# A change to a kernel

A Trainium2 kernel in raw Bass. Each change is traced through the code before it is run; then its result is given, and at the end why.

## The inputs

From the reference program:

~~~python
D_MODEL = 1024
BATCH = 1
SEQ = 1024
DEPTH = 1
DEC_BATCH = 1
DEC_SEQ = 1024
PAST_LEN = 128
N_HEADS_A = 8
HEAD_DIM_A = 64
DILATED_CONFIGS = ((128, 1), (512, 4), (2048, 16))
N_HEADS_B = 8
Q_LORA_RANK = 256
KV_LORA_RANK = 128
QK_NOPE_DIM = 64
QK_ROPE_DIM = 32
V_HEAD_DIM = 64
WIDTH_A = N_HEADS_A * HEAD_DIM_A
WIDTH_B = N_HEADS_B * V_HEAD_DIM
MIX_WIDTH = WIDTH_A + WIDTH_B
IN_PROJ_WIDTH = 3 * WIDTH_A + Q_LORA_RANK + KV_LORA_RANK + QK_ROPE_DIM
D_FF = 2816
CONV_WIDTH = 3
ROPE_THETA = 10000.0
EPS = 1e-6
Q_BLOCK = 128
NEG = -1e30
kernel_name = "hymba_dilated_mla_convffn_encoder"
_drawn_inputs = setup_inputs
def setup_inputs(seed: int = 0) -> dict:
    key = jax.random.key(seed)
    ks = jax.random.split(key, 20)
    f32 = jnp.float32
    def w(k, shape, fan_in):
        return jax.random.normal(k, shape, f32) * (fan_in ** -0.5)
    def gain(k, shape):
        return 1.0 + 0.1 * jax.random.normal(k, shape, f32)
    return {
        "x_prompt": jax.random.normal(ks[0], (BATCH, SEQ, D_MODEL), f32),
        "x_sample": jax.random.normal(ks[1], (DEC_BATCH, DEC_SEQ, D_MODEL), f32),
        "g_attn": gain(ks[2], (DEPTH, D_MODEL)),
        "w_in": w(ks[3], (DEPTH, D_MODEL, IN_PROJ_WIDTH), D_MODEL),
        "g_q_lora": gain(ks[4], (DEPTH, Q_LORA_RANK)),
        "w_uq": w(ks[5], (DEPTH, Q_LORA_RANK, N_HEADS_B * (QK_NOPE_DIM + QK_ROPE_DIM)), Q_LORA_RANK),
        "g_kv_lora": gain(ks[6], (DEPTH, KV_LORA_RANK)),
        "w_ukv": w(ks[7], (DEPTH, KV_LORA_RANK, N_HEADS_B * (QK_NOPE_DIM + V_HEAD_DIM)), KV_LORA_RANK),
        "g_out_a": gain(ks[8], (DEPTH, WIDTH_A)),
        "g_out_b": gain(ks[9], (DEPTH, WIDTH_B)),
        "w_o": w(ks[10], (DEPTH, MIX_WIDTH, D_MODEL), MIX_WIDTH),
        "g_ffn": gain(ks[11], (DEPTH, D_MODEL)),
        "w_up": w(ks[12], (DEPTH, D_MODEL, 2 * D_FF), D_MODEL),
        "w_conv": w(ks[13], (DEPTH, CONV_WIDTH, 2 * D_FF), CONV_WIDTH),
        "b_conv": 0.02 * jax.random.normal(ks[14], (DEPTH, 2 * D_FF), f32),
        "w_down": w(ks[15], (DEPTH, D_FF, D_MODEL), D_FF),
        "g_final": gain(ks[16], (D_MODEL,)),
    }
def setup_inputs(seed=0):
    import zlib
    import numpy as np
    out = dict(_drawn_inputs(seed))
    spreads = {}
    factors = {'b_conv': 5.052}
    for name, (base, spread) in spreads.items():
        noise = np.random.default_rng([zlib.crc32(name.encode()), seed]).standard_normal(out[name].shape)
        drawn = base * np.exp(spread * noise) if base else spread * noise
        out[name] = __import__('jax').numpy.asarray(drawn.astype(out[name].dtype))
    for name, factor in factors.items():
        out[name] = (out[name] * factor).astype(out[name].dtype)
    return out
~~~

## The kernel

This version passes the check below. Parts that the changes do not touch are left out, as marked.

~~~python
from contextlib import ExitStack
import concourse.bass as bass
from concourse import mybir
ALU = mybir.AluOpType
ACT = mybir.ActivationFunctionType
AXX = mybir.AxisListType.X
F32 = mybir.dt.float32
F32R = mybir.dt.float32r
BF16 = mybir.dt.bfloat16
P = 128
N_SEQ = 2
S = 1024
D = 1024
NT = S // P
NK = D // P
HEADS = 8
HA = 64
ROT = 32
HB = HA + ROT
WA = HEADS * HA
# ... lines 21 to 24 left out
COL = 256
# ... lines 26 to 30 left out
U_C, U_QK, U_V = 2, 4, 2
U_IN = U_C + U_QK + U_V
# ... lines 33 to 42 left out
ONE = 1
def encoder_kernel(nc: bass.Bass, x_seqs, g_attn, w_in, g_q, w_uq, g_kv, w_ukv, g_out, w_o, g_ffn,
                   w_up, conv_wb, w_down, g_final, ident, stack_ident, cos_a, sin_a, cos_b, sin_b,
                   log_count, out):
    with ExitStack() as ctx:
        used = set()
        def place(name, shape, dt, offset_kb):
            return nc.alloc_sbuf_tensor_at(name, shape, dt, offset=BASE + int(offset_kb * 1024))
# ... lines 51 to 53 left out
        R_O, R_C, R_Q, R_X, R_REST = 3.5, 35.5, 67.5, 131.5, 195.5
# ... lines 55 to 81 left out
        xt = [place(f"xt{i}", [P, D], F32, R_REST + 4 * i) for i in range(2)]
        at_hi = place("at_hi", [P, NK, S], F32R, R_X)
        at_lo = place("at_lo", [P, NK, S], F32R, R_X + 32)
        gin = place("gin", [P, D], F32, R_REST + 8)
# ... lines 86 to 97 left out
        logc = place("logc", [P, MASK_W], F32, R_Q + 56)
        st_a = dict(q=place("stqa", [P, NT, P], F32, R_REST), k=place("stka", [P, NT, P], F32, R_REST + 4),
                    v=place("stva", [P, NT, HA], F32, R_C + 29.75))
        ot_a = place("ot_a", [P, 2 * P], F32, R_C + 25)
        v2_a = [place(f"v2a{i}", [P, NT, P], F32R, R_Q + 48 + 4 * i) for i in range(2)]
        pr_a = [place(f"pr_a{i}", [P, S], F32, R_X + 56 + 4 * i) for i in range(2)]
        qh = [place(f"qh{i}", [P, S], F32R, R_Q + 32 + 16 * i) for i in range(2)]
        ql = [place(f"ql{i}", [P, S], F32R, R_Q + 36 + 16 * i) for i in range(2)]
        kh = [place(f"kh{i}", [P, S], F32R, R_Q + 40 + 16 * i) for i in range(2)]
        kl = [place(f"kl{i}", [P, S], F32R, R_Q + 44 + 16 * i) for i in range(2)]
        st_b = dict(q=place("stqb", [P, NT, HB], F32, R_REST), k=place("stkb", [P, NT, HB], F32, R_REST + 3),
                    v=place("stvb", [P, NT, HA], F32, R_REST + 6))
        ot_b = place("ot_b", [P, 2 * P], F32, R_C + 15)
        v2_b = [place(f"v2b{i}", [P, NT, P], F32R, R_C + 16 + 4 * i) for i in range(2)]
        pr_b = [place(f"pr_b{i}", [P, S], F32, R_C + 24 + 4 * i) for i in range(2)]
        qb = place("qb", [P, NT, HEADS * HB], F32, R_X)
        kb = place("kb", [P, NT, HEADS * HB], F32, R_X + 24)
        vb = place("vb", [P, NT, WA], F32, R_X + 48)
        NUQ, NUKV = HEADS * HB, HEADS * 2 * HA
        uq_hi = place("uq_hi", [P, 2, NUQ], F32R, R_Q)
        uq_lo = place("uq_lo", [P, 2, NUQ], F32R, R_Q + 6)
        ukv_hi = place("ukv_hi", [P, NUKV], F32R, R_Q + 12)
# ... lines 120 to 127 stand in the diff
        wo_hi = [place(f"wo_hi{i}", [P, NK, COL], F32R, R_X + 32 + 16 * i) for i in range(2)]
        wo_lo = [place(f"wo_lo{i}", [P, NK, COL], F32R, R_X + 40 + 16 * i) for i in range(2)]
        wost = place("wost", [P, NK, COL], F32, R_REST)
# ... lines 131 to 143 left out
        gfin = place("gfin", [P, D], F32, R_O + 20)
        junk3 = place("junk3", [P, D], BF16, R_O + 24)
        pair = [ctx.enter_context(nc.psum_tensor(f"pair{i}", [P, 2 * 512], F32)) for i in range(4)]
# ... lines 147 to 152 left out
        s_ss, s_std, s_rs, s_xn = sem("squares_summed"), sem("rms_ready"), sem("rrms_ready"), sem("tile_normalised")
# ... lines 154 to 157 left out
        s_bw, s_bhi, s_blo = sem("b_weights_landed"), sem("b_weights_hi"), sem("b_weights_lo")
        s_bmm, s_bea, s_bed = sem("b_product_ready"), sem("b_evicted_by_act"), sem("b_evicted_by_dve")
# ... lines 160 to 164 left out
        s_mi, s_mihi, s_mid = sem("misc_bank_filled"), sem("misc_hi_split"), sem("misc_bank_free")
        s_vhi, s_vlo = sem("v_hi_split"), sem("v_lo_split")
        s_x1 = [sem(f"residual_landed{i}") for i in range(3)]
        s_og, s_gf2 = sem("output_gain_landed"), sem("mlp_gain_landed")
# ... lines 169 to 179 left out
        def await_(eng, semaphore, value):
            eng.wait_ge(semaphore, value)
            eng.sem_inc(s_passed, 1)
        def begin(eng, s, ph):
            eng.wait_ge(s_phase, s * (PHASES * ENGINES) + (ph * ENGINES + ONE))
# ... lines 185 to 188 left out
        FIRST = 7
# ... lines 190 to 201 left out
        def _(sp):
# ... lines 203 to 222 left out
            def load_first(row):
                sp.dma_start(xt[0][:], x_v[row]).then_inc(s_x[0], 16)
                sp.dma_start(gin[:], g_attn.partition_broadcast(P)).then_inc(s_gin, 16)
            def load_input_weights(row):
                sp.dma_start(wst[:], w_in_v[:, :, 3 * WA:3 * WA + RQ]).then_inc(s_wst, 16)
                sp.dma_start(xt[1][:], x_v[row + 1]).then_inc(s_x[1], 16)
# ... lines 229 to 236 left out
            with sp.Fori(0, N_SEQ) as s:
                await_(sp, s_out, s * (16 * NT) + ONE)
                sp.dma_start(glora[:, 0:RQ], g_q.partition_broadcast(P)).then_inc(s_inw, 16)
                sp.dma_start(glora[:, RQ:RC], g_kv.partition_broadcast(P)).then_inc(s_inw, 16)
                for t in range(2, NT):
                    await_(sp, s_tr, s * (3 * NT) + t - 1)
                    sp.dma_start(xt[t % 2][:], x_v[s * NT + t]).then_inc(s_x[t % 2], 16)
                    if t in (2, 4, 6):
                        u = t // 2
                        await_(sp, s_wlo, s * U_ALL + u)
                        if u == 1:
                            sp.dma_start(wst[:, :, 0:KV_COLS], w_in_v[:, :, 3 * WA + RQ:3 * WA + RC + ROT]).then_inc(s_wst, 16)
                        else:
                            sp.dma_start(wst[:], w_in_v[:, :, (u - 2) * COL:(u - 1) * COL]).then_inc(s_wst, 16)
                with sp.Fori(2, U_QK + U_V) as j:
                    await_(sp, s_wlo, s * U_ALL + j + U_C)
                    sp.dma_start(wst[:], w_in_v[:, :, bass.ds(j * COL, COL)]).then_inc(s_wst, 16)
                for i, n in enumerate("qkv"):
                    await_(sp, s_evd, s * EV_SEQ + (2 * (i + 1) if i < 2 else 2 * i + 1) * NT + EV_CREDIT)
# ... lines 256 to 259 left out
                def attention(mixer, src_q, src_k, src_v, dst, width):
                    n0 = s * (2 * HEADS) + mixer * HEADS
                    srcs = dict(q=(src_q, width), k=(src_k, width), v=(src_v, HA))
                    if mixer == 0:
                        await_(sp, s_mi, n0 * 8 + 4)
                    for n in "qk":
                        stage(1, srcs[n][0], dst, srcs[n][1], n)
                    if mixer == 0:
                        await_(sp, s_vlo, n0 + 1)
                    stage(1, srcs["v"][0], dst, srcs["v"][1], "v")
                    with sp.Fori(0, HEADS - 2) as h:
                        n = n0 + h
                        await_(sp, s_mi, n * 8 + (FIRST - 1))
                        stage(h + 2, srcs["q"][0], dst, srcs["q"][1], "q")
                        await_(sp, s_vlo, n + 2)
                        stage(h + 2, srcs["v"][0], dst, srcs["v"][1], "v")
                        await_(sp, s_mi, n * 8 + (FIRST + 1))
                        stage(h + 2, srcs["k"][0], dst, srcs["k"][1], "k")
                def heads_landed(mixer):
                    for n, k in (("q", 32), ("k", 32), ("v", 16)):
                        await_(sp, s_st[n], (s * (2 * HEADS) + (mixer + 1) * HEADS) * k)
# ... lines 281 to 291 left out
                for i in range(3):
                    sp.dma_start(x1[:, i, :], x_v[s * NT + i]).then_inc(s_x1[i], 16)
                sp.dma_start(gout[:], g_out.partition_broadcast(P)).then_inc(s_og, 16)
                attention(1, qb, kb, vb, st_b, HB)
                heads_landed(1)
                await_(sp, s_mi, (s * (2 * HEADS) + (2 * HEADS - 1)) * 8 + (FIRST - 3))
                await_(sp, s_vlo, s * (2 * HEADS) + 2 * HEADS)
                sp.dma_start(wost[:], w_o_v[:, :, 0:COL]).then_inc(s_wst, 16)
# ... lines 300 to 302 left out
                for i in range(3, NT):
                    sp.dma_start(x1[:, i, :], x_v[s * NT + i]).then_inc(s_x1[i % 3], 16)
                with sp.Fori(1, U_O) as j:
                    await_(sp, s_wlo, s * U_ALL + j + U_IN)
                    sp.dma_start(wost[:], w_o_v[:, :, bass.ds(j * COL, COL)]).then_inc(s_wst, 16)
                def slot_free(u):
                    await_(sp, s_ulo, s * (6 * NCH) + u - 2)
# ... lines 310 to 317 left out
                await_(sp, s_xn, s * (4 * NT) + 2 * NT)
# ... lines 319 to 326 left out
                sp.dma_start(gfin[:], g_final.partition_broadcast(P)).then_inc(s_gf, 16)
                with sp.Fori(0, NCH - 1) as c:
                    for k, what in enumerate(("u0", "d0", "d1", "u1", "u2", "u3")):
                        slot_free(c * 6 + 4 + k)
                        if what[0] == "u":
                            b = int(what[1])
                            load_up(b, c + 1, (4 + k) % 3)
                            await_(sp, s_cv, (s * NCH + c) * 4 + b + 1)
# ... lines 335 to 339 left out
                    slot_free(6 * NCH - 2 + f)
                    load_down(f, NCH - 1, (6 * NCH - 2 + f) % 3)
# ... lines 342 to 348 stand in the diff
            for t in range(2):
                sp.wait_ge(s_x[t], 16 * (N_SEQ * NT // 2 + 1))
# ... lines 351 to 354 left out
        def _(pe):
# ... lines 356 to 372 left out
            with pe.Fori(0, N_SEQ) as s:
                def c_transposed(tc):
                    pe.wait_ge(s_cn, s * NT + tc + 1)
                    if tc >= 1:
                        pe.wait_ge(s_clo, s * NT + tc)
                    for k in range(3):
# ... lines 379 to 385 stand in the diff
                    if t + 1 < NT:
                        pe.wait_ge(s_xn, s * (4 * NT) + t + 2)
                        transpose_tile(xt[(t + 1) % 2], pair[2])
# ... lines 389 to 396 left out
                with pe.Fori(0, (U_QK + U_V) // 2) as j:
                    for e in range(2):
                        pe.wait_ge(s_wlo, s * U_ALL + j * 2 + U_C + e + 1)
                        for t in range(NT):
                            if e == 0 and t == 0:
# ... lines 402 to 409 stand in the diff
                        for k in range(4):
                            tile = src[:, 4 * (r % 2) + k, 0:P] if src is st_a["q"] or src is st_a["k"] else src[:, 4 * (r % 2) + k, 0:HB]
                            rows = P if tile.shape[-1] == P else HB
                            tr = pe.transpose(bank(4 + i)[0:rows, k * P:(k + 1) * P], tile, idn[:])
                        tr.then_inc(s_mi, 1)
                c_transposed(NT - 1)
                pe.wait_ge(s_const, 16 * 3)
                for n in "qk":
                    pe.wait_ge(s_st[n], s * (2 * HEADS * 32) + 32)
                first_rounds(st_a["q"], st_a["k"])
                end(pe)
                def attention(mixer, prep_q, prep_k, score_passes, v2, ot, prob, st, pt_hi, pt_lo):
                    n0 = s * (2 * HEADS) + mixer * HEADS
# ... lines 423 to 428 left out
                    def round_(r, m, heads_staged):
                        pe.wait_ge(s_mid, m + ONE)
# ... lines 431 to 433 left out
                    def pv(e, n, g, half):
                        if half != 1:
# ... lines 436 to 438 left out
                            pe.wait_ge(s_ot, n * 4 + (g + ONE))
# ... lines 440 to 447 left out
                    def osum(n, g, m):
                        pe.wait_ge(s_ot, n * 4 + (g + 1 + ONE))
                        pe.wait_ge(s_mid, m + ONE)
                        for i in range(2):
                            mm = pe.matmul(bank(7)[:, i * HA:(i + 1) * HA], ot[:, i * P:(i + 1) * P], stk[:],
                                           start=True, stop=True)
                        mm.then_inc(s_mi, 1)
                    def step(e, n, t, left):
                        pe.wait_ge(s_pr, n * 8 + t + 1)
                        for hb in range(2):
                            pe.wait_ge(s_ptlo, n * 16 + 2 * t + hb - 1 + LO_CREDIT)
                            for k in range(4):
                                c = (4 * hb + k) * P
                                tr = pe.transpose(bank(4 + hb)[:, k * P:(k + 1) * P], prob[t % 2][:, c:c + P], idn[:])
                            tr.then_inc(s_pt, 1)
                        if t + 3 < NT or left:
# ... lines 464 to 466 left out
                        elif left:
                            if t + 3 == NT:
                                pe.wait_ge(s_mid, n * 8 + (FIRST + 1 + ONE))
                            scores(1 - e, t + 3 - NT)
                    def body(e, n, left):
                        for off, t, use, a, m in steps(n, left):
                            if left or not off:
# ... lines 474 to 480 stand in the diff
                            elif t < 2 and left:
                                pv(e, n, 3, t)
                            elif t < 2:
                                pv(e, n, 3, None)
                            elif left:
                                pv(1 - e, n + 1, 0, 0)
                    pe.wait_ge(s_mid, n0 * 8 + (3 + ONE))
                    scores(0, 0)
                    scores(0, 1)
                    pe.wait_ge(s_pr, n0 * 8 + 1)
                    scores(0, 2)
                    for t in range(3):
                        step(0, n0, t, HEADS - 1)
                        round_(t, n0 * 8 + 4 + t, n0 + 2)
                    pv(0, n0, 0, 0)
                    with pe.Fori(0, HEADS // 2 - 1) as j:
                        for e in range(2):
# ... lines 498 to 510 stand in the diff
                pe.wait_ge(s_blo, s * 2 + 2)
# ... lines 512 to 517 stand in the diff
                    for a, b in ((0, 512), (512, NUQ)):
                        passes = []
                        for k in range(2):
# ... lines 521 to 523 left out
                    mm.then_inc(s_bmm, 1)
                    for a, b in ((0, 512), (512, 1024)):
                        mm = product(pair[2 + t % 2][:, a:b], [
# ... lines 527 to 539 stand in the diff
                    passes = []
                    for k in range(NK):
                        passes += [(wu_hi[b][:, k, :], at2_hi[:, k, tok]), (wu_hi[b][:, k, :], at2_lo[:, k, tok]),
# ... lines 543 to 557 left out
                def mlp_input(t):
                    pe.wait_ge(s_xn, s * (4 * NT) + 2 * NT + t + 1)
# ... lines 560 to 562 left out
                def wo_input(t):
                    pe.wait_ge(s_xn, s * (4 * NT) + NT + t + 1)
                    if t == 1:
                        pe.wait_ge(s_mid, s * (16 * HEADS) + (16 * HEADS + ONE))
# ... lines 567 to 570 left out
                for u in range(U_O):
                    pe.wait_ge(s_wlo, s * U_ALL + U_IN + u + 1)
# ... lines 573 to 591 left out
                def down(c, tail):
# ... lines 593 to 596 left out
                    for t in range(NT):
                        if t == (PART // P if tail else 0):
                            pe.wait_ge(s_hlo, (s * NCH + c) * 2 + (2 + ONE))
# ... lines 600 to 622 left out
        def _(act):
            def squares(src, n_cols, junk_buf, col, done, j0=0):
                act.activation(junk_buf[:, j0:j0 + n_cols], src, ACT.Square, accum_out=ss[:, col:col + 1]).then_inc(done, 1)
            def rms(col, n, n_cols, done, inc=True):
                op = act.activation(sd[:, col:col + n], ss[:, col:col + n], ACT.Sqrt, bias=eps[:, 0:1], scale=1.0 / n_cols)
                if inc:
                    op.then_inc(done, 1)
            def act_hi(t, src, idx, at_hi):
                act.wait_ge(s_tr, idx + 1)
                act.copy(at_hi[:, :, t * P:(t + 1) * P], src[:].rearrange("p (k n) -> p k n", k=NK)).then_inc(s_ahi, 1)
# ... lines 633 to 657 stand in the diff
                             bank(6)[:, 0:3 * P].rearrange("p (k n) -> p k n", k=3)).then_inc(s_chi, 1)
                act_hi(0, pair[2], tb, at_hi)
                w_split(1, wst[:, :, 0:KV_COLS], wc_hi[1][:])
                act.wait_ge(s_out, s * (16 * NT) + ONE)
                for t in range(NT):
# ... lines 663 to 672 left out
                    act.copy(c[:, RQ:RC + ROT], bank((2 * t + 1) % 4)[:, 0:KV_COLS]).then_inc(s_eva, 1)
# ... lines 674 to 679 left out
                    if t in (3, 5):
                        w_split(t // 2 + 1, wst[:], w_hi[t // 2 - 1][:])
                    if t >= 1:
                        c_hi(t - 1)
                with act.Fori(0, U_QK // 2) as j:
                    for e in range(2):
                        act.wait_ge(s_mm, s * (U_ALL * NT) + j * (2 * NT) + (U_C + e + 1) * NT)
# ... lines 687 to 693 stand in the diff
                        act.activation(prob[t % 2][:], pair[t % 2][:], ACT.Exp, bias=nm[:, t % 4:t % 4 + 1],
                                       scale=scale, accum_out=den[:, e, t:t + 1]).then_inc(s_pr, 1)
                    def round_(r, m, e):
                        act.wait_ge(s_mi, m + 1)
                        (hi_q if r < 2 else hi_k)(e, r % 2)
                    def v_split(e, heads_staged):
                        act.wait_ge(s_st["v"], heads_staged * 16)
                        act.copy(v2[e][:, :, 0:HA], st["v"][:]).then_inc(s_vhi, 1)
                    def first_round(i, r):
                        act.wait_ge(s_mi, n0 * 8 + i + 1)
                        (hi_q if r < 2 else hi_k)(0, r % 2, bank(4 + i))
                    def evict(n, g):
                        act.wait_ge(s_pv, n * 4 + g + 1)
                        act.copy(ot[:], bank(6)[:, 0:2 * P]).then_inc(s_ot, 1)
                    def next_probs(e, n, t, left):
                        if t + 1 < NT:
                            prob_tile(e, n, t + 1)
                        elif left:
                            prob_tile(1 - e, n + 1, 0)
                    def step(n, t):
                        for hb in range(2):
                            act.wait_ge(s_pt, n * 16 + 2 * t + hb + 1)
                            act.copy(pt_hi[t // 2 % 2][:, 4 * hb:4 * hb + 4, t % 2 * P:(t % 2 + 1) * P],
                                     bank(4 + hb).rearrange("p (k n) -> p k n", k=4)).then_inc(s_pthi, 1)
                    def body(e, n, left):
                        for off, t, use, a, m in steps(n, left):
                            if left or not off:
                                next_probs((e + off) % 2, n + off, t, left - off)
                            if use == "osum":
                                evict(n, a)
                            if left or not off:
                                step(n + off, t)
                            if use == "round":
# ... lines 727 to 732 stand in the diff
                        first_round(i, r)
                    act.copy(v2[0][:, :, 0:HA], v_first).then_inc(s_vhi, 1)
                    prob_tile(0, n0, 0)
                    for t in range(3):
                        prob_tile(0, n0, t + 1)
                        step(n0, t)
                        round_(t, n0 * 8 + 4 + t, 1)
                    v_split(1, n0 + 2)
                    with act.Fori(0, HEADS // 2 - 1) as j:
                        for e in range(2):
                            body(e, j * 2 + (n0 + e), 2)
                    body(0, n0 + (HEADS - 2), 1)
                    body(1, n0 + (HEADS - 1), 0)
# ... lines 746 to 750 left out
                act.wait_ge(s_st["v"], s * (2 * HEADS * 16) + 16)
                def b_weights_hi():
                    act.wait_ge(s_bw, (s * 2 + 2) * 16)
# ... lines 754 to 760 stand in the diff
                    act.copy(qb[:, t, :].rearrange("p (h x) -> p h x", x=HB)[:, :, 0:HA],
                             pair[t % 2][:, 0:NUQ].rearrange("p (h x) -> p h x", x=HB)[:, :, 0:HA]).then_inc(s_bea, 1)
                    act.wait_ge(s_bmm, s * (2 * NT) + 2 * t + 2)
                    act.copy(kb[:, t, :].rearrange("p (h x) -> p h x", x=HB)[:, :, 0:HA],
                             pair[2 + t % 2][:].rearrange("p (h x) -> p h x", x=2 * HA)[:, :, 0:HA]).then_inc(s_bea, 1)
                end(act)
                def o_stats(t):
                    act.activation(junk2[:, 0:WA], o[:, t, 0:WA], ACT.Square, accum_out=ss[:, 2 * t:2 * t + 1])
                    act.activation(junk2[:, WA:D], o[:, t, WA:D], ACT.Square, accum_out=ss[:, 2 * t + 1:2 * t + 2]).then_inc(s_ss, 1)
# ... lines 770 to 779 stand in the diff
                    act_hi(t, pair[2 + t % 2], tb + NT + t, at2_hi)
                    if t + 2 < NT:
                        o_stats(t + 2)
                    if t == 3:
                        w_split(U_IN + 1, wost[:], wo_hi[1][:])
                for u in range(2, U_O):
                    act.wait_ge(s_mm, s * (U_ALL * NT) + (U_IN + u - 1) * NT)
                    w_split(U_IN + u, wost[:], wo_hi[u % 2][:])
# ... lines 788 to 791 left out
                    split(u3, slot, wu_hi[b][:].rearrange("p k n -> p (k n)"))
                for b in range(2):
# ... lines 794 to 800 stand in the diff
                    x1_stats(t, 2 * NT)
                    if t >= 3:
# ... lines 803 to 806 left out
                def conv(b, c):
# ... lines 808 to 811 left out
                    if b == 3:
                        act.wait_ge(s_hlo, (s * NCH + c) * 2 + (1 + ONE))
                    if b == 1:
                        act.wait_ge(s_hlo, (s * NCH + c) * 2 + ONE)
                    act.activation(dst[:], pair[b % 2][:], ACT.Identity, bias=cw[b][:, 3:4], scale=cw[b][:, 1:2]).then_inc(s_ci, 1)
                def conv_half(c, half):
                    K = (s * NCH + c) * 4 + 3
                    tok = slice(half * H, half * H + H)
                    if half == 0:
                        act.wait_ge(s_uph, s + 1)
                        act.wait_ge(s_cw[3], (s * NCH + c + 1) * 16)
                        act.wait_ge(s_hlo, (s * NCH + c) * 2 + (1 + ONE))
                    else:
                        act.wait_ge(s_up, K + 1)
                    act.activation(cv[:, tok], pair[1][:, tok], ACT.Identity, bias=cw[3][:, 3:4],
                                   scale=cw[3][:, 1:2]).then_inc(s_cih if half == 0 else s_ci, 1)
# ... lines 828 to 864 left out
                chunk(0, True, False)
                with act.Fori(1, NCH - 1) as c:
# ... lines 867 to 878 stand in the diff
            def normalise(dst, src, gain, col, idx, halves=1):
                dve.wait_ge(s_std, idx + 1)
                dve.reciprocal(rs[:, col:col + halves], sd[:, col:col + halves]).then_inc(s_rs, 1)
                dve.wait_ge(s_rs, idx + 1)
                w = D // halves
                for i in range(halves):
                    c = slice(i * w, (i + 1) * w)
                    op = dve.scalar_tensor_tensor(dst[:, c], src[:, c], rs[:, col + i:col + i + 1], gain[:, c], ALU.mult, ALU.mult)
                op.then_inc(s_xn, 1)
# ... lines 888 to 901 left out
            for s_free, n in ((s_ptlo, LO_CREDIT), (s_evd, EV_CREDIT), (s_ya, YA_CREDIT), (s_mid, ONE), (s_ot, ONE),
                              (s_hlo, ONE), (s_phase, ONE), (s_out, ONE)):
                for _ in range(n):
                    dve.sem_inc(s_free, 1)
# ... lines 906 to 918 stand in the diff
                tb = s * (3 * NT)
                def w_split(u, src, hi, lo):
                    unit_lo(s * U_ALL + u, src, hi, lo)
                def xnorm(t):
                    normalise(xt[t % 2][:], xt[t % 2][:], gin[:], 2 * t, xb + t)
# ... lines 924 to 929 left out
                w_split(1, wst[:, :, 0:KV_COLS], wc_hi[1][:], wc_lo[1][:])
                dve.wait_ge(s_inw, (s + 1) * 64)
                for t in range(NT):
# ... lines 933 to 943 left out
                    rotate(krot[:, t, :].unsqueeze(1), c[:, RC:RC + ROT].unsqueeze(1), cosb[:, t, :], sinb[:, t, :], 1, ROT,
                           pra[t % 2][:, 0:ROT].unsqueeze(1), prb[t % 2][:, 0:ROT].unsqueeze(1), s * ROT_SEQ + t, s_cn)
                    if t in (3, 5):
                        w_split(t // 2 + 1, wst[:], w_hi[t // 2 - 1][:], w_lo[t // 2 - 1][:])
                    if t >= 1:
                        c_lo(t - 1)
                heads4 = lambda a: a.rearrange("p (h x) -> p h x", x=HA)
                with dve.Fori(0, U_QK // 2) as j:
                    for e in range(2):
                        for t in range(NT):
                            dve.wait_ge(s_mm, s * (U_ALL * NT) + j * (2 * NT) + (U_C + e) * NT + t + 1)
                            rotate(heads4(qk[:, t, bass.ds(j * (2 * COL) + e * COL, COL)]), heads4(bank(t % 4)[:, 0:COL]),
                                   cosa[:, t, :], sina[:, t, :], COL // HA, HA, heads4(pra[t % 2][:]), heads4(prb[t % 2][:]),
                                   s * ROT_SEQ + j * (2 * NT) + (e + 1) * NT + t, s_evd)
                        w_split(j * 2 + 4 + e, wst[:], w_hi[e][:], w_lo[e][:])
                for u in range(U_V):
                    for t in range(NT):
                        dve.wait_ge(s_mm, s * (U_ALL * NT) + (U_C + U_QK + u) * NT + t + 1)
# ... lines 962 to 968 stand in the diff
                        sc = pair[t % 2][:]
                        if mixer == 0:
                            await_(dve, s_sc, idx + 1)
# ... lines 972 to 977 left out
                        dve.tensor_scalar(n, m, -scale, None, ALU.mult).then_inc(s_nm, 1)
                    def round_(r, e, idx):
                        dve.wait_ge(s_mihi, idx + 1)
                        (lo_q if r < 2 else lo_k)(e, r % 2)
                    def v_split(e, idx):
                        dve.wait_ge(s_vhi, idx + 1)
                        dve.tensor_tensor(v2[e][:, :, HA:P], st["v"][:], v2[e][:, :, 0:HA].bitcast(F32), ALU.subtract).then_inc(s_vlo, 1)
                    def sums(e, g):
                        dve.reciprocal(rden[:, g % 2 * 2:g % 2 * 2 + 2], den[:, e, 2 * g:2 * g + 2]).then_inc(s_rden, 1)
                    def osum(e, n, g, col, m):
                        r2 = slice(g % 2 * 2, g % 2 * 2 + 2)
                        dve.wait_ge(s_mi, m + 1)
                        dve.wait_ge(s_rden, n * 4 + g + 1)
                        dve.tensor_tensor(o[:, 2 * g:2 * g + 2, bass.ds(col, HA)],
                                          bank(7)[:, 0:2 * HA].rearrange("p (i x) -> p i x", i=2),
                                          rden[:, r2].unsqueeze(2).to_broadcast([P, 2, HA]), ALU.mult).then_inc(s_mid, 1)
                    def step(n, t):
                        for hb in range(2):
                            dve.wait_ge(s_pthi, n * 16 + 2 * t + hb + 1)
                            dst = (slice(None), slice(4 * hb, 4 * hb + 4), slice(t % 2 * P, (t % 2 + 1) * P))
                            dve.tensor_tensor(pt_lo[t // 2 % 2][dst], bank(4 + hb).rearrange("p (k n) -> p k n", k=4),
                                              pt_hi[t // 2 % 2][dst].bitcast(F32), ALU.subtract).then_inc(s_ptlo, 1)
                    def body(e, n, col, left):
                        for off, t, use, a, m in steps(n, left):
                            if use == "osum":
                                sums(e, a)
                            if left or not off:
                                step(n + off, t)
                                if t + 3 < NT or left - off:
                                    row_max((t + 3) % NT, (n + off) * 8 + t + 3)
                            if t == 5 and not left:
                                between()
                            if use == "round":
# ... lines 1011 to 1016 stand in the diff
                        dve.wait_ge(s_mihi, n0 * 4 + i + 1)
                        (lo_q if r < 2 else lo_k)(0, r % 2, bank(4 + i))
                    for i, r in enumerate(HEAD0[:3]):
                        first_round(i, r)
                    row_max(0, n0 * 8)
                    first_round(3, HEAD0[3])
                    row_max(1, n0 * 8 + 1)
                    dve.wait_ge(s_vhi, n0 + 1)
                    dve.tensor_tensor(v2[0][:, :, HA:P], v_first, v2[0][:, :, 0:HA].bitcast(F32), ALU.subtract).then_inc(s_vlo, 1)
                    row_max(2, n0 * 8 + 2)
                    for t in range(3):
                        step(n0, t)
                        row_max(t + 3, n0 * 8 + t + 3)
                        round_(t, 1, n0 * 4 + 4 + t)
                    v_split(1, n0 + 1)
                    with dve.Fori(0, HEADS // 2 - 1) as j:
                        for e in range(2):
                            body(e, j * 2 + (n0 + e), j * (2 * HA) + (mixer * WA + e * HA), 2)
                    body(0, n0 + (HEADS - 2), mixer * WA + (HEADS - 2) * HA, 1)
                    body(1, n0 + (HEADS - 1), mixer * WA + (HEADS - 1) * HA, 0)
                def lo_of(dst, hi, r0, r1):
                    def go(e, half, src=bank(7)):
                        c = slice(half * 512, half * 512 + 512)
                        dve.tensor_tensor(dst[e][r0:r1, c], src[r0:r1, :], hi[e][r0:r1, c].bitcast(F32),
                                          ALU.subtract).then_inc(s_mid, 1)
                    return go
                dve.wait_ge(s_logc, (s + 1) * 16)
                def b_weights_lo():
                    dve.wait_ge(s_bhi, s * 2 + 1)
                    dve.tensor_tensor(uq_lo[:], uq_st[:], uq_hi[:].bitcast(F32), ALU.subtract).then_inc(s_blo, 1)
# ... lines 1047 to 1053 stand in the diff
                    dve.wait_ge(s_bea, s * (2 * NT) + 2 * t + 1)
                    rotate(by_head(qb[:, t, :], HB)[:, :, HA:HB], by_head(pair[t % 2][:, 0:NUQ], HB)[:, :, HA:HB],
                           cosb[:, t, :], sinb[:, t, :], HEADS, ROT, pba[t % 2][:], pbb[t % 2][:],
                           s * ROT_SEQ + (1 + U_QK) * NT + t, s_bed)
                    dve.tensor_copy(by_head(kb[:, t, :], HB)[:, :, HA:HB], krot[:, t, :].unsqueeze(1).to_broadcast([P, HEADS, ROT]))
                    dve.wait_ge(s_bea, s * (2 * NT) + 2 * t + 2)
                    dve.tensor_copy(by_head(vb[:, t, :], HA), by_head(pair[2 + t % 2][:], 2 * HA)[:, :, HA:2 * HA]).then_inc(s_bed, 1)
                end(dve)
                def onorm(t):
# ... lines 1063 to 1072 stand in the diff
                    if u == 0:
                        dve.wait_ge(s_x1[t % 3], (s * len(range(t % 3, NT, 3)) + t // 3 + 1) * 16)
                    dve.wait_ge(s_mm, s * (U_ALL * NT) + (U_IN + u) * NT + t + 1)
                    col = slice(u * COL, (u + 1) * COL)
                    dve.tensor_tensor(x1[:, t, col], bank(t % 4)[:, 0:COL], x1[:, t, col], ALU.add).then_inc(s_evd, 1)
# ... lines 1078 to 1082 left out
                for t in range(NT):
                    act_lo(t, pair[2 + t % 2], tb + NT + t, at2_hi, at2_lo)
                    if t + 2 < NT:
                        onorm(t + 2)
                    if t >= 1:
                        add_unit(0, t - 1)
                    if t == 3:
                        w_split(U_IN + 1, wost[:], wo_hi[1][:], wo_lo[1][:])
                add_unit(0, NT - 1)
                w_split(U_IN + 2, wost[:], wo_hi[0][:], wo_lo[0][:])
# ... lines 1093 to 1128 left out
                def hidden_halves(c):
                    K = (s * NCH + c) * 4 + 3
                    i = (s * NCH + c) * 2 + 1
                    u, left, right = pair[1], cw[3][:, 0:1], cw[3][:, 2:3]
                    dve.wait_ge(s_cih, s + 1)
                    dve.scalar_tensor_tensor(cv[:, 1:H], u[:, 0:H - 1], left, cv[:, 1:H], ALU.mult, ALU.add).then_inc(s_th, 1)
# ... lines 1135 to 1142 left out
                    dve.scalar_tensor_tensor(cv[:, H:S], u[:, H - 1:S - 1], left, cv[:, H:S], ALU.mult, ALU.add).then_inc(s_c0, 1)
# ... lines 1144 to 1149 left out
                def add_down(t, c):
                    dve.wait_ge(s_dn, (s * NCH + c) * NT + t + 1)
                    dve.tensor_tensor(x1[:, t, :], pair[2 + t % 2][:], x1[:, t, :], ALU.add).then_inc(s_ya, 1)
# ... lines 1153 to 1176 left out
                for b in range(2, 4):
                    split_up(b, b, b % 3)
                chunk(0, True, False)
# ... lines 1180 to 1194 stand in the diff
    def rotary(width):
        half = width // 2
        inv = (np.float32(10000.0) ** (-np.arange(half, dtype=np.float32) * np.float32(2.0 / width))).astype(np.float32)
# ... lines 1198 to 1201 left out
    ca, sa = rotary(HA)
    cb, sb = rotary(ROT)
# ... lines 1204 to 1208 left out
    return dict(ident=eye, stack_ident=np.concatenate([np.eye(HA, dtype=np.float32)] * 2, 0),
# ... lines 1210 to 1235 left out
~~~

## The check

Each version is built for the chip and then run in the instruction-level simulator with its race detector on. The run must end, and the outputs must be finite and agree with the reference within bounds. A version can fail by a data race, a semaphore race, a deadlock, NaN or inf, wrong values, a read of memory that it has not written, or a refusal by the build. The simulator fills memory that was never written with NaN and refuses most reads of bytes that still belong to an earlier tile.

## Change 1, to the kernel above

~~~diff
--- before.py
+++ after.py
@@ -120,8 +120,8 @@
         ukv_lo = place("ukv_lo", [P, NUKV], F32R, R_Q + 16)
         uq_st = place("uq_st", [P, 2, NUQ], F32, R_Q + 20)
         ukv_st = place("ukv_st", [P, NUKV], F32, R_Q + 26)
-        pba = [place(f"pba{i}", [P, HEADS, ROT], F32, R_Q + 30 + 2 * i) for i in range(2)]
-        pbb = [place(f"pbb{i}", [P, HEADS, ROT], F32, R_Q + 31 + 2 * i) for i in range(2)]
+        pba = [place(f"pba{i}", [P, HEADS, ROT], F32, R_C + 26 + 2 * i) for i in range(2)]
+        pbb = [place(f"pbb{i}", [P, HEADS, ROT], F32, R_C + 27 + 2 * i) for i in range(2)]
         x1 = place("x1", [P, NT, D], F32, R_C)
         at2_hi = place("at2_hi", [P, NK, S], F32R, R_Q)
         at2_lo = place("at2_lo", [P, NK, S], F32R, R_Q + 32)
@@ -342,7 +342,7 @@
                 await_(sp, s_up, (s * NCH + NCH) * 4)
                 load_input_weights(s * (-NT) + NT)
                 for t in range(NT):
-                    await_(sp, s_xn, s * (4 * NT) + 3 * NT + t + 1)
+                    await_(sp, s_xn, s * (4 * NT) + 3 * NT + t + 2)
                     sp.dma_start(out_v[s * NT + t], x1[:, t, :]).then_inc(s_out, 16)
                 end(sp)
             sp.wait_ge(s_out, N_SEQ * 16 * NT + ONE)
@@ -379,7 +379,7 @@
                         tr = pe.transpose(bank(6)[:, k * P:(k + 1) * P], cr[tc % 2][:, k * P:(k + 1) * P], idn[:])
                     tr.then_inc(s_ctr, 1)
                 pe.wait_ge(s_ya, s * (NCH * NT) + YA_CREDIT)
-                pe.wait_ge(s_xn, s * (4 * NT) + 1)
+                pe.wait_ge(s_xn, s * (3 * NT) + 1)
                 transpose_tile(xt[0], pair[2])
                 for t in range(NT):
                     pe.wait_ge(s_alo, s * (3 * NT) + t + 1)
@@ -402,8 +402,10 @@
                                 pe.wait_ge(s_eva, s * (U_C * NT) + U_C * NT)
                             pe.wait_ge(s_evd, s * EV_SEQ + j * (2 * NT) + e * NT + t - 3 + EV_CREDIT)
                             unit(t, w_hi[e], w_lo[e], COL, bank(t % 4), at_hi, at_lo)
-                def first_rounds(src_q, src_k):
+                def first_rounds(src_q, src_k, ready=None):
                     for i, r in enumerate(HEAD0):
+                        if ready and i in (0, 2):
+                            pe.wait_ge(ready[0], ready[1 + i // 2])
                         src = src_q if r < 2 else src_k
                         if i == 2:
                             pe.wait_ge(s_clo, s * NT + NT)
@@ -474,7 +476,7 @@
                                 step((e + off) % 2, n + off, t, left - off)
                             if use == "round":
                                 round_(a, m, n + (2 if a == 3 else 3))
-                            if use == "osum":
+                            if use == "osum" and not (a == 3 and not left):
                                 osum(n, a, m)
                             if off == 0:
                                 pv(e, n, t // 2 - 1, t % 2)
@@ -498,13 +500,14 @@
                             body(e, j * 2 + (n0 + e), 2)
                     body(0, n0 + (HEADS - 2), 1)
                     body(1, n0 + (HEADS - 1), 0)
+                    return lambda: osum(n0 + (HEADS - 1), 3, n0 * 8 + (8 * HEADS - 1))
                 def prep(dst_rows, src):
                     def go(half):
                         for i in range(4):
                             tr = pe.transpose(bank(7)[0:dst_rows, i * P:(i + 1) * P], src[:, 4 * half + i, :], idn[:])
                         tr.then_inc(s_mi, 1)
                     return go
-                attention(0, prep(P, st_a["q"]), prep(P, st_a["k"]),
+                last_osum = attention(0, prep(P, st_a["q"]), prep(P, st_a["k"]),
                           lambda e, q, k: [(q2[e][:, q], khh[e][:, k]), (q2[e][:, q], kll[e][:, k])],
                           v2_a, ot_a, pr_a, st_a, pt_hi_a, pt_lo_a)
                 end(pe)
@@ -512,6 +515,7 @@
                 for t in range(NT):
                     tok = slice(t * P, (t + 1) * P)
                     if t == 1:
+                        last_osum()
                         pe.wait_ge(s_mid, s * (16 * HEADS) + (8 * HEADS + ONE))
                     if t >= 2:
                         pe.wait_ge(s_bed, s * (2 * NT) + 2 * (t - 2) + 2)
@@ -527,13 +531,13 @@
                             (ct_hi[:, 2, tok], ukv_hi[:, a:b]), (ct_hi[:, 2, tok], ukv_lo[:, a:b]),
                             (ct_lo[:, 2, tok], ukv_hi[:, a:b])])
                     mm.then_inc(s_bmm, 1)
-                pe.wait_ge(s_bed, s * (2 * NT) + 2 * NT)
-                first_rounds(qb, kb)
+                first_rounds(qb, kb, (s_bed, s * (2 * NT) + (2 * NT - 2), s * (2 * NT) + 2 * NT))
                 end(pe)
-                attention(1, prep(HB, st_b["q"]), prep(HB, st_b["k"]),
+                last_osum = attention(1, prep(HB, st_b["q"]), prep(HB, st_b["k"]),
                           lambda e, q, k: [(qh[e][0:HB, q], kh[e][0:HB, k]), (qh[e][0:HB, q], kl[e][0:HB, k]),
                                            (ql[e][0:HB, q], kh[e][0:HB, k])],
                           v2_b, ot_b, pr_b, st_b, pt_hi_b, pt_lo_b)
+                last_osum()
                 end(pe)
                 def up_half(b, half):
                     tok = slice(half * H, half * H + H)
@@ -633,25 +637,25 @@
             def load_table(func):
                 act.activation(warm[:], eps[:], func).then_inc(s_warm, 1)
             act.wait_ge(s_eps, 1)
-            def tile_stats(t, s):
+            def tile_stats(t, s, i):
                 act.wait_ge(s_x[t % 2], s * (16 * NT // 2) + 16 * (t // 2 + 1))
                 squares(xt[t % 2][:], D, junk, 2 * t, s_ss)
-                act.wait_ge(s_ss, s * (4 * NT) + t + 1)
+                act.wait_ge(s_ss, i + 1)
                 rms(2 * t, 1, D, s_std)
             def unit_hi(i, src, dst):
                 act.wait_ge(s_wst, (i + 1) * 16)
                 act.copy(dst, src).then_inc(s_whi, 1)
             load_table(ACT.Sqrt)
-            tile_stats(0, 0)
+            tile_stats(0, 0, 0)
             unit_hi(0, wst[:], wc_hi[0][:])
-            tile_stats(1, 0)
+            tile_stats(1, 0, 1)
             with act.Fori(0, N_SEQ) as s:
                 xb = s * (4 * NT)
                 tb = s * (3 * NT)
                 def w_split(u, src, dst):
                     unit_hi(s * U_ALL + u, src, dst)
                 def stats(t):
-                    tile_stats(t, s)
+                    tile_stats(t, s, xb + t)
                 def c_hi(tc):
                     act.wait_ge(s_ctr, s * NT + tc + 1)
                     act.copy(ct_hi[:, :, tc * P:(tc + 1) * P],
@@ -687,7 +691,7 @@
                         w_split(j * 2 + 4 + e, wst[:], w_hi[e][:])
                 c_hi(NT - 1)
                 end(act)
-                def attention(mixer, hi_q, hi_k, v2, ot, prob, st, scale, pt_hi, v_first, between):
+                def attention(mixer, hi_q, hi_k, v2, ot, prob, st, scale, pt_hi, v_first, between, near_end):
                     n0 = s * (2 * HEADS) + mixer * HEADS
                     def prob_tile(e, n, t):
                         act.wait_ge(s_nm, n * 8 + t + 1)
@@ -727,6 +731,8 @@
                                 round_(a, m, 1 - e if a == 3 else e)
                             if t == 5 and not left:
                                 between()
+                            if t == 0 and not left:
+                                near_end()
                             if off and t == 2 and left > 1:
                                 v_split(e, n + 3)
                     for i, r in enumerate(HEAD0):
@@ -754,7 +760,7 @@
                     act.copy(uq_hi[:], uq_st[:]).then_inc(s_bhi, 1)
                     act.copy(ukv_hi[:], ukv_st[:]).then_inc(s_bhi, 1)
                 attention(0, hi_of(q2, P), hi_of(khh, P), v2_a, ot_a, pr_a, st_a, SCALE_A, pt_hi_a, st_a["v"][:],
-                          b_weights_hi)
+                          b_weights_hi, lambda: None)
                 end(act)
                 for t in range(NT):
                     act.wait_ge(s_bmm, s * (2 * NT) + 2 * t + 1)
@@ -770,10 +776,11 @@
                     act.wait_ge(s_ss, xb + NT + t + 1)
                     rms(2 * t, 2, WA, s_std)
                 load_table(ACT.Exp)
+                def first_o_stats():
+                    act.wait_ge(s_mid, (s * (2 * HEADS) + (2 * HEADS - 1)) * 8 + (FIRST - 3 + 1 + ONE))
+                    o_stats(0)
                 attention(1, hi_of(qh, HB), hi_of(kh, HB), v2_b, ot_b, pr_b, st_b, SCALE_B, pt_hi_b, vb[:, :, 0:HA],
-                          lambda: w_split(U_IN, wost[:], wo_hi[0][:]))
-                act.wait_ge(s_mid, (s * (2 * HEADS) + (2 * HEADS - 1)) * 8 + (FIRST - 3 + 1 + ONE))
-                o_stats(0)
+                          lambda: w_split(U_IN, wost[:], wo_hi[0][:]), first_o_stats)
                 o_stats(1)
                 end(act)
                 for t in range(NT):
@@ -794,7 +801,7 @@
                     split_up(b, 0, 1, b)
                 def x1_stats(t, base):
                     squares(x1[:, t, :], D, junk2 if base == 2 * NT else junk3, 2 * t, s_ss)
-                    act.wait_ge(s_ss, xb + base + t + 1)
+                    act.wait_ge(s_ss, xb + (base + t + 1))
                     rms(2 * t, 1, D, s_std)
                 for t in range(NT):
                     act.wait_ge(s_evd, s * EV_SEQ + (U_ALL - U_C - 1) * NT + t + 1 + EV_CREDIT)
@@ -867,12 +874,12 @@
                     chunk(c, False, False)
                 chunk(NCH - 1, False, True)
                 load_table(ACT.Sqrt)
+                tile_stats(0, s + 1, xb + 3 * NT)
                 unit_hi((s + 1) * U_ALL, wst[:], wc_hi[0][:])
                 for t in range(NT):
                     act.wait_ge(s_ya, (s * NCH + NCH - 1) * NT + t + 1 + YA_CREDIT)
-                    x1_stats(t, 3 * NT)
-                for t in range(2):
-                    tile_stats(t, s + 1)
+                    x1_stats(t, 3 * NT + 1)
+                tile_stats(1, s + 1, xb + 4 * NT + 1)
                 end(act)
         @block.vector
         def _(dve):
@@ -906,13 +913,13 @@
             def unit_lo(i, src, hi, lo):
                 dve.wait_ge(s_whi, i + 1)
                 dve.tensor_tensor(lo, src, hi.bitcast(F32), ALU.subtract).then_inc(s_wlo, 1)
-            def first_tile(t, s):
+            def first_tile(t, s, i):
                 if t == 0:
                     dve.wait_ge(s_gin, (s + 1) * 16)
-                normalise(xt[t][:], xt[t][:], gin[:], 2 * t, s * (4 * NT) + t)
-            first_tile(0, 0)
+                normalise(xt[t][:], xt[t][:], gin[:], 2 * t, i)
+            first_tile(0, 0, 0)
             unit_lo(0, wst[:], wc_hi[0][:], wc_lo[0][:])
-            first_tile(1, 0)
+            first_tile(1, 0, 1)
             dve.wait_ge(s_const, 16 * 3)
             with dve.Fori(0, N_SEQ) as s:
                 xb = s * (4 * NT)
@@ -962,7 +969,7 @@
                         dve.tensor_copy(va[:, t, u * COL:(u + 1) * COL], bank(t % 4)[:, 0:COL]).then_inc(s_evd, 1)
                 c_lo(NT - 1)
                 end(dve)
-                def attention(mixer, lo_q, lo_k, v2, st, scale, pt_hi, pt_lo, v_first, between):
+                def attention(mixer, lo_q, lo_k, v2, st, scale, pt_hi, pt_lo, v_first, between, near_end):
                     n0 = s * (2 * HEADS) + mixer * HEADS
                     def row_max(t, idx):
                         m, n = mx[:, t % 4:t % 4 + 1], nm[:, t % 4:t % 4 + 1]
@@ -1011,6 +1018,8 @@
                                 round_(a, 1 - e if a == 3 else e, n * 4 + (7 if a == 3 else 8 + a))
                             if use == "osum":
                                 osum(e, n, a, col, m)
+                            if t == 0 and not left:
+                                near_end()
                             if off and t == 2 and left > 1:
                                 v_split(e, n + 2)
                     def first_round(i, r):
@@ -1047,7 +1056,7 @@
                     dve.wait_ge(s_bhi, s * 2 + 2)
                     dve.tensor_tensor(ukv_lo[:], ukv_st[:], ukv_hi[:].bitcast(F32), ALU.subtract).then_inc(s_blo, 1)
                 attention(0, lo_of(q2, q2, HA, P), lo_of(kll, khh, 0, P), v2_a, st_a, SCALE_A, pt_hi_a, pt_lo_a,
-                          st_a["v"][:], b_weights_lo)
+                          st_a["v"][:], b_weights_lo, lambda: None)
                 end(dve)
                 for t in range(NT):
                     by_head = lambda a, x: a.rearrange("p (h x) -> p h x", x=x)
@@ -1063,10 +1072,11 @@
                     if t >= 2:
                         dve.wait_ge(s_tr, tb + NT + t - 1)
                     normalise(xn[t % 2], o[:, t, :], gout, 2 * t, xb + NT + t, halves=2)
+                def first_onorm():
+                    dve.wait_ge(s_og, (s + 1) * 16)
+                    onorm(0)
                 attention(1, lo_of(ql, qh, 0, HB), lo_of(kl, kh, 0, HB), v2_b, st_b, SCALE_B, pt_hi_b, pt_lo_b,
-                          vb[:, :, 0:HA], lambda: w_split(U_IN, wost[:], wo_hi[0][:], wo_lo[0][:]))
-                dve.wait_ge(s_og, (s + 1) * 16)
-                onorm(0)
+                          vb[:, :, 0:HA], lambda: w_split(U_IN, wost[:], wo_hi[0][:], wo_lo[0][:]), first_onorm)
                 onorm(1)
                 end(dve)
                 def add_unit(u, t):
@@ -1180,15 +1190,15 @@
                 with dve.Fori(1, NCH - 1) as c:
                     chunk(c, False, False)
                 chunk(NCH - 1, False, True)
+                first_tile(0, s + 1, xb + 3 * NT)
                 dve.wait_ge(s_gf, (s + 1) * 16)
                 for t in range(NT):
                     add_down(t, NCH - 1)
                     if t >= 1:
-                        normalise(x1[:, t - 1, :], x1[:, t - 1, :], gfin, 2 * (t - 1), xb + 3 * NT + t - 1)
-                normalise(x1[:, NT - 1, :], x1[:, NT - 1, :], gfin, 2 * (NT - 1), xb + 4 * NT - 1)
-                first_tile(0, s + 1)
+                        normalise(x1[:, t - 1, :], x1[:, t - 1, :], gfin, 2 * (t - 1), xb + 3 * NT + t)
+                normalise(x1[:, NT - 1, :], x1[:, NT - 1, :], gfin, 2 * (NT - 1), xb + 4 * NT)
                 unit_lo((s + 1) * U_ALL, wst[:], wc_hi[0][:], wc_lo[0][:])
-                first_tile(1, s + 1)
+                first_tile(1, s + 1, xb + 4 * NT + 1)
                 end(dve)
 def tables():
     import numpy as np
~~~

### Trace

1. Hunks in order.
 - `pba`/`pbb` move from R_Q+30..34 to R_C+26..30.
 - SP store wait on `s_xn` becomes +t+2.
 - PE wait for the first tile becomes `s * (3 * NT) + 1`.
 - `first_rounds` gains staged `s_bed` waits (banks 4 to 7, `qb`, `kb`).
 - The last osum of a mixer leaves `body` and is returned as a lambda (bank 7, `ot`, `s_mi`).
 - Mixer 0 issues it at t == 1 of the B projection. Mixer 1 issues it before `end(pe)`.
 - `tile_stats` takes an index. ACT and DVE get `near_end`, which runs `o_stats(0)` and `onorm(0)` inside the last head.
 - The next sequence's tile 0 statistics and normalisation move ahead of the final norms; tile 1 stays at the end.

2. Buffer move. Each tile is 8*32*4 = 1 KiB: `pba0` 26..27, `pbb0` 27..28, `pba1` 28..29, `pbb1` 29..30 of R_C. `ot_a` is 25..26, so it is not touched. `stva` is 29.75..31.75 and overlaps `pbb1`. Its last readers are ACT's `v_split` and then DVE's, which waits on `s_vhi`. DVE writes `pbb1` later in its own stream. `pr_b` (24..32) is written by `prob_tile`, which waits on `s_nm`, and DVE makes that after all the rotates. The placement of `c`, `ct_hi`, `ct_lo` and `krot` is left out. The visible claims at 25, and at 24 and 16 for mixer 1, contradict nothing.

3. Why the move matters: can ACT write `qh[0]` (R_Q+32..36) while DVE still rotates t=7? Under the new early wait, yes. The old `pba1`/`pbb1` occupied 32..34; the new place removes that overlap.

4. `first_rounds` with `ready`. `s_bed` rises by 2 per t, so 14 means t=0..6 evicted and 16 means all. Round i writes bank 4+i. Banks 4 and 5 are `pair[2]`, last used at t=6. ACT's `kb` copy feeds `s_bea`, and DVE waits for that before its `vb` copy, so 14 frees them. Banks 6 and 7 are `pair[3]`, t=7, freed at 16, which is awaited at i=2. For data, a round with r%2 == 0 reads rows 0..3 and r%2 == 1 reads 4..7. `HEAD0` is left out. DVE runs `HEAD0[:3]` before `row_max(0)`, which needs q half 0 and both k halves, so `HEAD0[3]` is 1. The remaining question is whether 3 sits at i<2; the printed lines do not show it, and the natural order 0,2,3,1 fits the wait at i=2.

5. ACT's copy `v2[0] <- vb[:, :, 0:HA]` includes row 7. It follows the ACT waits for all four first rounds, and rounds 2 and 3 are issued after `s_bed` 16. Thus `vb` is complete.

6. Last osum, mixer 0. `s_mi` counts 4 + 28 rounds + 32 osums = 64 per mixer, and the final osum has index `n0*8 + 63`, which equals `n0 * 8 + (8 * HEADS - 1)`. PE does B projection t=0 into `pair[0]` and `pair[2]` first. `pair[0]` held scores 6, read before `s_pr`. Banks 4 and 5 held probability transposes, whose copies the final pv needs; its wait line is left out. Then `last_osum` waits on `s_ot` and `s_mid` and writes bank 7. The wait for `8 * HEADS + ONE` follows before t=1 touches `pair[3]`. The `s_ot` wait also frees bank 6.

7. Could that cycle? DVE's final osum waits for PE. PE's t=0 needs `s_blo` = 2s+2, made at t == 5 of DVE's last body, before that osum. ACT's last evict needs only `s_pv`. No cycle. Until then `ot_a` has no later writer. For mixer 1 the call falls directly after the last body, the same order as before.

8. `near_end`. ACT waits for `s_mid` = n*8+5+ONE, which is osum 0 of the last head, index n*8+4. That covers `o` tiles 0 and 1. DVE issued that osum before its own t == 0 entry. ACT's evict in that iteration precedes `near_end`, and DVE's osum there precedes its own. DVE then waits on `s_std`, and ACT needs nothing later from DVE to supply it. `steps` is left out. The t == 5 hook shows one entry per t; `pv(e, n, 3, None)` for t < 2 suggests a single such entry, and the printed lines do not show that it is t=0. The placements of `junk2` and `xn`, now written while pv 3 may run, are left out too.

9. Order at the sequence end, s=0. `s_xn` gives 1..8 input, 9..16 output, 17..24 MLP input, 25 next tile 0, 26..33 final, 34 next tile 1. SP waits for 24+t+2 = 26+t, the final norm of t. DVE indices: 24, 24+t for t-1 (t=1 gives 25, count 26), last 32 (count 33), then 33 (count 34). ACT `s_ss` waits: 25; base 25 gives 26+t; then 34. In sequence 1, t=2 waits for 32+3 = 35. All match.

10. PE's coefficient `3 * NT` looks wrong beside `4 * NT`. Tile 0's increment is count 1 for s=0 and 25 for s=1. The expression gives 1 and 24+1 = 25. With `N_SEQ = 2` both are exact. Tile 1 then waits for 34 = 32+0+2. The preceding `s_ya` wait holds PE until the last `add_down` has read `pair[2]`/`pair[3]`.

11. Does ACT overwrite `sd[:, 0]` while DVE reads it for next tile 0? `x1_stats(0, ...)` comes after `s_ya` for t=0 of the last chunk. DVE issues that `add_down` after `first_tile(0)`, whose reciprocal has already met `s_rs`. Ordered. `rs[:, 0]` is reused by DVE alone, with the intermediate waits.

12. Is `xt[0]` loaded in time? Its load precedes the printed `await_(sp, s_up, ...)` only in unprinted lines, but the old order had no later place for it either: the stores and `end(sp)` follow. Tile 0 statistics write `junk`, whose place is left out, while the last down products may run.

13. The base test still selects `junk3` for 25, since 25 != 16. `gin` is awaited at (s+2)*16. Sqrt follows the last exponentials, and no new operand type appears.

14. Weighing: no fault follows from the printed lines. The riskiest new access is PE's early transpose of `xt[0]` in sequence 1, closed by count 25 after `first_tile(0, s + 1, xb + 3 * NT)`. What stays open are the unseen places of `junk`, `junk2` and `xn`, the order in `HEAD0` and the entries of `steps`; a fault there would most likely be a data race. The forecast is that the version passes.

Verdict before the run: it passes the check (chance of passing: 77 in 100).

### Result

The version passed the check.

## Why change 1 passed

A near version failed with a data race:

~~~text
RaceCondition: Single-core race (core 0)
WRITE(qh0_119) without proper synchronization with prior op READ(pba1_145) which is DVE instruction #713, but this WRITE is only synchronized with DVE instructions through #709.
Prior Instruction I-10505 : DVE TensorTensor wait:S[rotary_products]>=R[DVE_tmp_10502] out=[dt.float32@qb_135_set+5440:[[6144, 128], [96, 8], [1, 32]]] in=[dt.float32@pba1_145_set:[[256, 128], [1, 256]], dt.float32@pbb1_147_set:[[256, 128], [1, 256]]] op=AluOpType.add  update:S[b_evicted_by_dve]++1
[cut]
~~~

From that version to this one:

~~~diff
--- before.py
+++ after.py
@@ -121,6 +121,6 @@
         uq_st = place("uq_st", [P, 2, NUQ], F32, R_Q + 20)
         ukv_st = place("ukv_st", [P, NUKV], F32, R_Q + 26)
-        pba = [place(f"pba{i}", [P, HEADS, ROT], F32, R_Q + 30 + 2 * i) for i in range(2)]
-        pbb = [place(f"pbb{i}", [P, HEADS, ROT], F32, R_Q + 31 + 2 * i) for i in range(2)]
+        pba = [place(f"pba{i}", [P, HEADS, ROT], F32, R_C + 26 + 2 * i) for i in range(2)]
+        pbb = [place(f"pbb{i}", [P, HEADS, ROT], F32, R_C + 27 + 2 * i) for i in range(2)]
         x1 = place("x1", [P, NT, D], F32, R_C)
         at2_hi = place("at2_hi", [P, NK, S], F32R, R_Q)
~~~

The early start of `first_rounds` is the most fragile place. Its first wait is `s * (2 * NT) + (2 * NT - 2)`, 14 for s=0. `s_bed` rises twice per t, so 14 covers t=0..6 only, and DVE may still be rotating t=7 when the rounds at i=0 and 1 fill banks 4 and 5. The first q copy then writes `qh[0]` at R_Q+32..36.

In the near version `pba1` was at R_Q+32..33 and `pbb1` at 33..34, inside that range. Its message names that pair: the write of `qh0` against the read of `pba1` by the DVE add that increments `b_evicted_by_dve`. The write was ordered only through #709, likely the last copy of t=6, while the add is #713. The writer's line is cut; it is likely ACT's first-round copy.

The move to `R_C + 26 + 2 * i` and `R_C + 27 + 2 * i` puts the scratch at R_C+26..30, away from `qh[0]`. The new neighbour `pr_b` (R_C+24..32) is written only after `s_nm`, which DVE raises after all rotates. Before this change the PE wait for `2 * NT` evictions (16) preceded every first round and protected the old place.

The rule comes from code and message: bytes that another engine reads may be rewritten only after a wait covering its last read. A chip run of the near version is not run.

The trace in hindsight. The forecast was right. Step 3 decided it: it saw that the early wait lets `qh[0]` be written during the t=7 rotate and that the move removes the overlap, which is what the near version's message shows. Step 2 closed the new place against `pr_b`. Recounted, 14 and 16 for `s_bed`, 25 for the early `xt[0]`, 26+t for the stores and 34 for tile 1 all hold. Steps 4, 8 and 12 rested on left-out lines: `HEAD0`, `steps`, the places of `junk`, `junk2` and `xn`, and the load of `xt[0]`. The pass settles for the simulator that these raise no detected race or deadlock.

To carry over. When a wait is lowered so that a consumer starts before the producer's last iteration, list every scratch buffer that iteration still reads and compare its bytes with the buffers the early consumer's chain writes.
